# A change to a kernel

A Trainium2 kernel in Tile for eight cores. Each change is traced through the code before it is run; then its result is given, and at the end why.

## The inputs

From the reference program:

~~~python
D_MODEL = 1024
BATCH = 1
SEQ = 1024
DEPTH = 1
POOL_WINDOWS = (2, 4, 8, 16)
POOL_GROUPS = len(POOL_WINDOWS)
POOL_WIDTH = D_MODEL // 2
POOL_GROUP_DIM = POOL_WIDTH // POOL_GROUPS
HEAD_DIM = 64
N_Q_HEADS = D_MODEL // 128
N_KV_HEADS = 2
Q_PER_KV = N_Q_HEADS // N_KV_HEADS
ATTN_WIDTH = N_Q_HEADS * HEAD_DIM
KV_WIDTH = N_KV_HEADS * HEAD_DIM
WINDOW = 128
BLOCK = WINDOW
ROPE_THETA = 10000.0
N_BRANCHES = 2
IN_COLS = POOL_WIDTH + ATTN_WIDTH + 2 * KV_WIDTH + N_BRANCHES * D_MODEL
SPLITS = (POOL_WIDTH, POOL_WIDTH + ATTN_WIDTH, POOL_WIDTH + ATTN_WIDTH + KV_WIDTH,
          POOL_WIDTH + ATTN_WIDTH + 2 * KV_WIDTH)
N_GROUPS = 4
EXPERTS_PER_GROUP = 8
N_EXPERTS = N_GROUPS * EXPERTS_PER_GROUP
TOP_K = 2
D_EXPERT = D_MODEL // 2
MOE_BLOCK = 128
ALPHA = (2 * DEPTH) ** 0.25
BETA = (8 * DEPTH) ** -0.25
LN_EPS = 1e-5
kernel_name = "hybrid_pool_bandattn_hiermoe_encoder"
_drawn_inputs = setup_float32
def setup_float32(seed: int = 0) -> dict:
    key = jax.random.key(0)
    ks = jax.random.split(key, 24)
    n = jax.random.normal
    f32 = jnp.float32
    C = POOL_GROUP_DIM
    return {
        "x": n(ks[0], (BATCH, SEQ, D_MODEL), f32),
        "w_in": n(ks[1], (DEPTH, D_MODEL, IN_COLS), f32) * D_MODEL ** -0.5,
        "b_in": 0.02 * n(ks[2], (DEPTH, IN_COLS), f32),
        "w_pool_mix": n(ks[3], (DEPTH, POOL_GROUPS, C, C), f32) * C ** -0.5,
        "b_pool_mix": 0.02 * n(ks[4], (DEPTH, POOL_GROUPS, C), f32),
        "pool_scale": 1.0 + 0.1 * n(ks[5], (DEPTH, POOL_WIDTH), f32),
        "attn_sink": 0.5 * n(ks[6], (DEPTH, N_Q_HEADS), f32),
        "w_pool_br": n(ks[7], (DEPTH, POOL_WIDTH, D_MODEL), f32) * POOL_WIDTH ** -0.5,
        "w_attn_br": n(ks[8], (DEPTH, ATTN_WIDTH, D_MODEL), f32) * ATTN_WIDTH ** -0.5,
        "w_o": n(ks[9], (DEPTH, D_MODEL, D_MODEL), f32) * D_MODEL ** -0.5 * BETA,
        "ln1_g": 1.0 + 0.02 * n(ks[10], (DEPTH, D_MODEL), f32),
        "ln1_b": 0.02 * n(ks[11], (DEPTH, D_MODEL), f32),
        "w_router_group": n(ks[12], (DEPTH, D_MODEL, N_GROUPS), f32) * D_MODEL ** -0.5,
        "b_router_group": 0.01 * n(ks[13], (DEPTH, N_GROUPS), f32),
        "w_router_expert": n(ks[14], (DEPTH, D_MODEL, N_EXPERTS), f32) * D_MODEL ** -0.5,
        "b_router_expert": 0.01 * n(ks[15], (DEPTH, N_EXPERTS), f32),
        "w_gate": n(ks[16], (DEPTH, N_EXPERTS, D_MODEL, D_EXPERT), f32) * D_MODEL ** -0.5,
        "w_up": n(ks[17], (DEPTH, N_EXPERTS, D_MODEL, D_EXPERT), f32) * D_MODEL ** -0.5,
        "w_down": n(ks[18], (DEPTH, N_EXPERTS, D_EXPERT, D_MODEL), f32) * D_EXPERT ** -0.5 * BETA,
        "ln2_g": 1.0 + 0.02 * n(ks[19], (DEPTH, D_MODEL), f32),
        "ln2_b": 0.02 * n(ks[20], (DEPTH, D_MODEL), f32),
    }
def setup_float32(seed=0):
    import zlib
    import numpy as np
    out = dict(_drawn_inputs(seed))
    spreads = {}
    factors = {'b_in': 5.678,
     'b_pool_mix': 5.576,
     'attn_sink': 29.696,
     'b_router_group': 28.661,
     'b_router_expert': 23.646,
     'ln2_g': 8.05,
     'ln2_b': 8.368}
    for name, (base, spread) in spreads.items():
        noise = np.random.default_rng([zlib.crc32(name.encode()), seed]).standard_normal(out[name].shape)
        drawn = base * np.exp(spread * noise) if base else spread * noise
        out[name] = __import__('jax').numpy.asarray(drawn.astype(out[name].dtype))
    for name, factor in factors.items():
        out[name] = (out[name] * factor).astype(out[name].dtype)
    return out
def setup_inputs():
    return {k: jnp.asarray(v).astype(jnp.bfloat16) for k, v in setup_float32(0).items()}
~~~

## The kernel

This version passes the check below. Parts that the changes do not touch are left out, as marked.

~~~python
import numpy as np
import ml_dtypes
import concourse.bass as bass
import concourse.tile as tile
from concourse import mybir
from concourse.replica_groups import CoreAddress, get_dma_mask_from_physical, logical_to_physical_core_id
BF = mybir.dt.bfloat16
F32 = mybir.dt.float32
I32 = mybir.dt.int32
U32 = mybir.dt.uint32
ACT = mybir.ActivationFunctionType
ALU = mybir.AluOpType
AX = mybir.AxisListType
ALPHA = 2.0 ** 0.25
EPS = 1e-5
GRP = [list(range(8))]
CAPE = 192
CAPR = 96
NSLOT = 4 * CAPE
NB = NSLOT // 128
NR = 8 * CAPR
ALL3 = ("core_a", "core_b", "hbm")
def input_shard_spec():
    e = (None, ALL3, None, None)
    return {"w_gate": e, "w_up": e, "w_down": e}
def _tables():
    bf = ml_dtypes.bfloat16
    pos = np.arange(-128, 1152, dtype=np.float32)
    inv = (10000.0 ** (-np.arange(0, 64, 2, dtype=np.float32) / 64)).astype(np.float32)
    ang = (pos[:, None] * inv[None, :]).astype(np.float32)
    cs = np.concatenate([np.cos(ang), np.sin(ang)], axis=1).astype(np.float32)
    i = np.arange(128)
    mask = np.zeros((8, 128, 384), np.float32)
    mask[:, :, :128] = np.where(i[None, :] >= i[:, None], 0.0, -1e30)
    mask[:, :, 256:] = np.where(i[None, :] <= i[:, None], 0.0, -1e30)
    mask[0, :, :128] = -1e30
    mask[7, :, 256:] = -1e30
    own = np.zeros((8, 128, 4, 128), np.float32)
    halo = np.zeros((8, 16, 4, 128), np.float32)
    for c in range(8):
        for g, w in enumerate((2, 4, 8, 16)):
            for t in range(128):
                T = 128 * c + t
                lo, hi = max(T - w // 2, 0), min(T - w // 2 + w, 1024)
                for s in range(lo, hi):
                    r = s - 128 * c
                    if r < 0:
                        halo[c, r + 8, g, t] += 1.0 / (hi - lo)
                    elif r >= 128:
                        halo[c, 8 + r - 128, g, t] += 1.0 / (hi - lo)
                    else:
                        own[c, r, g, t] += 1.0 / (hi - lo)
                own[c, t, g, t] -= 1.0
    eb = np.zeros((8, 128, 4), np.float32)
    for c in range(8):
        eb[c] = 4 * c + np.arange(4)
    fx = np.zeros((128, 9 + 12), np.float32)
    fx[:, 0:9] = 4.0 * np.arange(9)
    fx[:, 10::2] = 4096.0
    ident = np.eye(128, dtype=np.float32)
    sel = np.zeros((14, 14, 128), np.float32)
    for r in range(14):
        sel[r, r] = 1.0
    upper = (i[:, None] < i[None, :]).astype(np.float32)
    iota = np.tile(np.arange(256, dtype=np.float32), (128, 1))
    tokc = np.zeros((128, 8, 4, 4), np.float32)
    tokc[:, :, :, 0] = i[:, None, None]
    tokc[:, :, :, 1] = 128.0 * np.arange(8)[None, :, None]
    tokc[:, :, :, 3] = (CAPR * np.arange(8) - 4096.0)[None, :, None]
    cb = np.concatenate([ident, upper, iota, tokc.reshape(128, 128)], axis=1)
    csw = cs.reshape(10, 128, 64)
    pf = np.zeros((8, 128, 196 + 21 + 128), np.float32)
    pb = np.zeros((8, 128, 896 + 512), np.float32)
    for c in range(8):
        pf[c, :, 0:192] = csw[c:c + 3].transpose(1, 0, 2).reshape(128, 192)
        pf[c, :, 192:196] = eb[c]
        pf[c, :, 196:217] = fx
        pf[c, :, 217:345] = ident
        pb[c, :, 0:384] = mask[c]
        pb[c, :, 384:896] = own[c].reshape(128, 512)
        pb[c, 0:16, 896:1408] = halo[c].reshape(16, 512)
    return pf, pb.astype(bf), cb.astype(bf), sel.reshape(14, 1792).astype(bf)
def kernel(tc, ins, outs):
    nc = tc.nc
    pf_np, pb_np, cb_np, sel_np = _tables()
    pf_d = nc.inline_tensor(pf_np, name="pf_tab")
    pb_d = nc.inline_tensor(pb_np, name="pb_tab")
    cb_d = nc.inline_tensor(cb_np, name="cb_tab")
    sel_d = nc.inline_tensor(sel_np, name="sel_tab")
    x = ins["x"]
    w_in = ins["w_in"][0]
    pid = nc.sync.partition_id()
    lpid = bass_max0(nc, pid)
    rpid = bass_min7(nc, pid)
    from contextlib import ExitStack
    with ExitStack() as st:
        pc = st.enter_context(tc.sbuf_pool(name="const", bufs=1))
        pw = st.enter_context(tc.sbuf_pool(name="wts", bufs=1))
        pk = st.enter_context(tc.sbuf_pool(name="work", bufs=1))
        pp = st.enter_context(tc.psum_pool(name="ps", bufs=8))
        dp = st.enter_context(tc.tile_pool(name="dram", bufs=1, space=bass.MemoryType.DRAM))
        def bank(dt=F32):
            n = 512 if dt == F32 else 1024
            return pp.tile([128, n], dt, name="bank")
        x1b = pk.tile([128, 1024], BF, name="x1b")
        xa1 = pk.tile([128, 1024], F32, name="xa1")
        keep = pk
        mix = ExitStack()
        pk = mix.enter_context(tc.sbuf_pool(name="mixer", bufs=1))
# ... lines 110 to 112 left out
        def bulk(out, in_, after=None):
            i = nc.sync.dma_start(out=out, in_=in_)
            if chain:
                tc.add_manual_dep(i.ins, chain[-1].ins.name, mybir.DependencyInfo(mybir.DependencyClass.NoSync, mybir.DependencyReason.DATA), reason="load order")
            if len(chain) >= 4:
                tc.add_manual_dep(i.ins, chain[-4].ins.name, mybir.DependencyInfo(mybir.DependencyClass.Sync, mybir.DependencyReason.DATA), reason="load pacing")
            if after is not None:
                tc.add_manual_dep(i.ins, getattr(after, "ins", after).name, mybir.DependencyInfo(mybir.DependencyClass.Sync, mybir.DependencyReason.DATA), reason="load after")
            chain.append(i)
        xr = pk.tile([128, 3, 1024], BF, name="xr")
        nc.sync.dma_start(out=xr[:, 1], in_=x[0, bass.ds(pid * 128, 128), :])
        nc.sync.dma_start(out=xr[:, 0], in_=x[0, bass.ds(lpid * 128, 128), :])
        nc.sync.dma_start(out=xr[:, 2], in_=x[0, bass.ds(rpid * 128, 128), :])
        cb = pc.tile([128, 640], BF, name="cb")
        nc.scalar.dma_start(out=cb[:], in_=cb_d[:, :])
        ident, upper, iota, tokc = cb[:, 0:128], cb[:, 128:256], cb[:, 256:512], cb[:, 512:640]
        wA = pw.tile([128, 8, 768], BF, name="wA")
        wP = pw.tile([128, 8, 512], BF, name="wP")
        wGp = [pw.tile([128, 16, 512], BF, name=f"wG{i}") for i in range(2)]
        wG = [wGp[0][:, 0:8], wGp[0][:, 8:16], wGp[1][:, 0:8], wGp[1][:, 8:16]]
        kview = lambda a, c0, c1: a[:, c0:c1].rearrange("(k p) f -> p k f", p=128)
        for h in range(2):
            bulk(wA[:, 4 * h:4 * h + 4], kview(w_in[512 * h:512 * h + 512], 512, 1280))
        sel = pc.tile([14, 1792], BF, name="sel")
        nc.scalar.dma_start(out=sel[:], in_=sel_d[:, :])
        rows = pc.tile([14, 512], BF, name="rows")
        nc.vector.memset(rows[:], 0.0)
        nc.scalar.dma_start(out=rows[0:1, :], in_=ins["b_in"][0:1, 512:1024])
        nc.scalar.dma_start(out=rows[1:2, 0:256], in_=ins["b_in"][0:1, 1024:1280])
        nc.scalar.dma_start(out=rows[2:6, :], in_=ins["b_in"][0, 1280:3328].rearrange("(r f) -> r f", f=512))
        for i, n in enumerate(("ln1_g", "ln1_b", "ln2_g", "ln2_b")):
            nc.scalar.dma_start(out=rows[6 + 2 * i:8 + 2 * i, :], in_=ins[n][0].rearrange("(r f) -> r f", f=512))
        pf = pc.tile([128, 345], F32, name="pf")
        nc.sync.dma_start(out=pf[:], in_=pf_d[bass.ds(pid, 1), :, :].rearrange("b p f -> p (b f)"))
        cs = pf[:, 0:192].rearrange("p (b f) -> p b f", b=3)
        eb, fx, idf = pf[:, 192:196], pf[:, 196:217], pf[:, 217:345]
        pbt = pc.tile([128, 1408], BF, name="pbt")
        nc.sync.dma_start(out=pbt[:], in_=pb_d[bass.ds(pid, 1), :, :].rearrange("b p f -> p (b f)"))
        mask, pown, phal = pbt[:, 0:384], pbt[:, 384:896], pbt[0:16, 896:1408]
        sink = pc.tile([128, 8], BF, name="sink")
        nc.scalar.dma_start(out=sink[:], in_=ins["attn_sink"][0:1, :].to_broadcast([128, 8]))
        sinkf = pc.tile([128, 8], F32, name="sinkf")
        nc.vector.tensor_copy(sinkf[:], sink[:])
        bulk(wP[:], kview(w_in, 0, 512))
        bulk(wG[0], kview(w_in, 1280, 1792))
        wmix = pw.tile([128, 4, 128], BF, name="wmix")
        bulk(wmix[:], ins["w_pool_mix"][0].rearrange("g c d -> c g d"))
        bmix = pc.tile([4, 128], BF, name="bmix")
        nc.scalar.dma_start(out=bmix[:], in_=ins["b_pool_mix"][0])
        psc = pc.tile([4, 128], BF, name="psc")
        nc.scalar.dma_start(out=psc[:], in_=ins["pool_scale"][0].rearrange("(g d) -> g d", g=4))
        bulk(wG[1], kview(w_in, 1792, 2304))
        wpb = pw.tile([128, 4, 1024], BF, name="wpb")
        bulk(wpb[:], ins["w_pool_br"][0].rearrange("(k p) f -> p k f", p=128))
        wrb = pc.tile([128, 8, 36], BF, name="wrb")
        bulk(wrb[:, :, 0:4], ins["w_router_group"][0].rearrange("(k p) f -> p k f", p=128))
        bulk(wrb[:, :, 4:36], ins["w_router_expert"][0].rearrange("(k p) f -> p k f", p=128))
        brb = pc.tile([1, 36], BF, name="brb")
        nc.scalar.dma_start(out=brb[:, 0:4], in_=ins["b_router_group"][0:1, :])
        nc.scalar.dma_start(out=brb[:, 4:36], in_=ins["b_router_expert"][0:1, :])
        for i in (2, 3):
            bulk(wG[i], kview(w_in, 1280 + 512 * i, 1792 + 512 * i))
        wab = pw.tile([128, 4, 1024], BF, name="wab")
        bulk(wab[:], ins["w_attn_br"][0].rearrange("(k p) f -> p k f", p=128))
        wo = pw.tile([128, 8, 1024], BF, name="wo")
        for h in range(2):
            bulk(wo[:, 4 * h:4 * h + 4], ins["w_o"][0][512 * h:512 * h + 512].rearrange("(k p) f -> p k f", p=128))
        xd = dp.tile([1024, 1024], BF, name="xd")
        ysd = dp.tile([NR, 1024], BF, name="ysd")
        zt = pc.tile([128, 256], BF, name="zt")
        nc.gpsimd.memset(zt[:], 0.0)
        def after(a, b, sync=False):
            cls = mybir.DependencyClass.Sync if sync else mybir.DependencyClass.NoSync
            tc.add_manual_dep(getattr(a, "ins", a), b.ins.name, mybir.DependencyInfo(cls, mybir.DependencyReason.DATA), reason="order")
        ones1 = pc.tile([1, 128], BF, name="ones1")
        nc.vector.memset(ones1[:], 1.0)
        ones1f = pc.tile([1, 128], F32, name="ones1f")
        nc.vector.memset(ones1f[:], 1.0)
        onesf = pc.tile([128, 128], F32, name="onesf")
        nc.gpsimd.memset(onesf[:], 1.0)
        onesb = pc.tile([128, 128], BF, name="onesb")
        nc.vector.memset(onesb[:], 1.0)
        eg, eu, ed = [], [], []
        def ealloc(e):
            t = pw.tile([128, 16, 512], BF, name=f"egu{e}", tag=("egu0", "egu1", "wG0", "wG1")[e])
            eg.append(t[:, 0:8])
            eu.append(t[:, 8:16])
            ed.append(pw.tile([128, 4, 1024], BF, name=f"ed{e}", tag=("ed0", "ed1", "wP", "wab")[e]))
        ealloc(0)
        ealloc(1)
        def load_gu(e, after=None, part=range(4)):
            for c in part:
                h = c // 2
                kk = slice(4 * h, 4 * h + 4)
                w, n = ((eg, "w_gate"), (eu, "w_up"))[c % 2]
                bulk(w[e][:, kk], ins[n][0, e, 512 * h:512 * h + 512].rearrange("(k p) f -> p k f", p=128), after)
        def load_d(e, after=None):
            for h in range(2):
                bulk(ed[e][:, 2 * h:2 * h + 2], ins["w_down"][0, e, 256 * h:256 * h + 256].rearrange("(k p) f -> p k f", p=128), after)
        load_gu(0)
        load_d(0)
        load_gu(1)
        PEO = tc.manual_schedule(engines={mybir.EngineType.PE})
        PEO.__enter__()
        warm = bank()
        for i in range(30):
            nc.tensor.matmul(warm[:, 0:128], lhsT=onesb[:], rhs=onesb[:], start=True, stop=True)
        xT = {}
        def xtrans(b):
            ps = bank(BF)
            for k in range(8):
                nc.tensor.transpose(ps[:, 128 * k:128 * k + 128], xr[:, b, 128 * k:128 * k + 128], ident)
            t = pk.tile([128, 8, 128], BF, name=f"xT{b}")
            nc.vector.tensor_copy(t[:].rearrange("p k f -> p (k f)"), ps[:])
            xT[b] = t
        for b in (1, 0, 2):
            xtrans(b)
        xTh = pk.tile([128, 8, 16], BF, name="xTh")
        nc.gpsimd.tensor_copy(xTh[:, :, 0:8], xT[0][:, :, 120:128])
        nc.gpsimd.tensor_copy(xTh[:, :, 8:16], xT[2][:, :, 0:8])
        xa = pk.tile([128, 1024], F32, name="xa")
        nc.gpsimd.tensor_scalar(xa[:], xr[:, 1], ALPHA, None, op0=ALU.mult)
        def proj(out, lhs, w, n, boff=None, ks=range(8)):
            for k in ks:
                nc.tensor.matmul(out, lhsT=lhs[:, k], rhs=w[:, k], start=(k == 0), stop=(k == 7 and boff is None))
            if boff is not None and 7 in ks:
                nc.tensor.matmul(out, lhsT=sel[:, 128 * boff:128 * boff + 128], rhs=rows[:, 0:n], start=False, stop=True)
        psq = bank()
        pskv = [bank(), bank(), bank()]
        for ks in (range(0, 4), range(4, 8)):
            for b in range(3):
                proj(pskv[b][:, 0:256], xT[b][:], wA[:, :, 512:768], 256, 1, ks)
            proj(psq[:, 0:512], xT[1][:], wA[:, :, 0:512], 512, 0, ks)
        qr = pk.tile([128, 4, 2, 64], BF, name="qr")
        kr = pk.tile([128, 3, 2, 64], BF, name="kr")
        vv = pk.tile([128, 3, 128], BF, name="vv")
        def rope(src, b, H):
            cosb = cs[:, b, 0:32].unsqueeze(1).to_broadcast([128, 2 * H, 32])
            sinb = cs[:, b, 32:64].unsqueeze(1).to_broadcast([128, 2 * H, 32])
            a = p2.tile([128, H, 2, 32], F32, name=f"ra{H}") if H == 2 else pk.tile([128, H, 2, 32], F32, name=f"ra{H}")
            s = p2.tile([128, H, 2, 32], F32, name=f"rs{H}") if H == 2 else pk.tile([128, H, 2, 32], F32, name=f"rs{H}")
            src2 = src.rearrange("p (h r) -> p h r", r=32)
            nc.vector.tensor_tensor(a[:].rearrange("p h t r -> p (h t) r"), src2, cosb, op=ALU.mult)
            nc.vector.tensor_tensor(s[:].rearrange("p h t r -> p (h t) r"), src2, sinb, op=ALU.mult)
            return a, s
        for b in range(3):
            a, s = rope(pskv[b][:, 0:128], b, 2)
# ... lines 260 to 271 left out
        ub = pk.tile([128, 512], BF, name="ub")
        nc.scalar.copy(ub[:], pu[:])
        ps = bank(BF)
        for b in range(3):
            nc.tensor.transpose(ps[:, 128 * b:128 * b + 128], kr[:, b].rearrange("p v d -> p (v d)"), ident)
        kT = pk.tile([128, 384], BF, name="kT")
        nc.vector.tensor_copy(kT[:], ps[:, 0:384])
        ps = bank(BF)
        for j in range(4):
            nc.tensor.transpose(ps[:, 128 * j:128 * j + 128], qr[:, j].rearrange("p v d -> p (v d)"), ident)
        qT = pk.tile([128, 4, 128], BF, name="qT")
        nc.vector.tensor_copy(qT[:].rearrange("p j t -> p (j t)"), ps[:, 0:512])
        mx = pk.tile([128, 8], F32, name="mx")
        nmx = pk.tile([128, 8], F32, name="nmx")
        lsum = pk.tile([128, 8], F32, name="lsum")
        P = {}
        def score(h):
            v, j = h // 4, h % 4
            ps = bank()
            nc.tensor.matmul(ps[:, 0:384], lhsT=qT[64 * v:64 * v + 64, j], rhs=kT[64 * v:64 * v + 64, :], start=True, stop=True)
            sm = p2.tile([128, 384], F32, name="sm")
            nc.vector.tensor_tensor_reduce(out=sm[:], in0=ps[:, 0:384], in1=mask, scale=0.125, scalar=sinkf[:, h:h + 1],
                                           op0=ALU.add, op1=ALU.max, accum_out=mx[:, h:h + 1])
            nc.gpsimd.tensor_scalar(nmx[:, h:h + 1], mx[:, h:h + 1], -1.0, None, op0=ALU.mult)
            pb = p4.tile([128, 384], BF, name="P")
            nc.scalar.activation(pb[:], sm[:], ACT.Exp, bias=nmx[:, h:h + 1], scale=1.0, accum_out=lsum[:, h:h + 1])
            P[h] = pb
        PTs = {}
        def ptrans(h):
            ps = bank(BF)
            for b in range(3):
                nc.tensor.transpose(ps[:, 128 * b:128 * b + 128], P[h][:, 128 * b:128 * b + 128], ident)
            PT = p2.tile([128, 384], BF, name="PT")
            if h % 2:
                nc.scalar.copy(PT[:], ps[:, 0:384])
            else:
                nc.vector.tensor_copy(PT[:], ps[:, 0:384])
            PTs[h] = PT
        def pv(h):
            v = h // 4
            for b in range(3):
                nc.tensor.matmul(po[:, 64 * h:64 * h + 64], lhsT=PTs[h][:, 128 * b:128 * b + 128], rhs=vv[:, b, 64 * v:64 * v + 64],
                                 start=(b == 0), stop=(b == 2))
        gt = pk.tile([128, 4, 512], BF, name="gt")
        def gate(i):
            ps = bank()
            proj(ps[:], xT[1][:], wG[i], 512, 2 + i)
            nc.scalar.activation(gt[:, i], ps[:], ACT.Tanh, scale=0.5)
        po = bank()
        score(0)
# ... lines 322 to 324 left out
        uh = pk.tile([16, 512], BF, name="uh")
# ... lines 326 to 329 left out
        for g in range(4):
            gs = slice(128 * g, 128 * g + 128)
            nc.tensor.matmul(pq[:, gs], lhsT=ub[:, gs], rhs=pown[:, gs], start=True, stop=False)
            nc.tensor.matmul(pq[:, gs], lhsT=uh[:, gs], rhs=phal[:, gs], start=False, stop=True)
        pT = pk.tile([128, 512], BF, name="pT")
# ... lines 335 to 343 left out
        bsT = pk.tile([128, 80], F32, name="bsT")
# ... lines 345 to 348 left out
        br = pc.tile([1, 36], F32, name="br")
# ... lines 350 to 354 left out
        mT = pk.tile([128, 4, 128], BF, name="mT")
# ... lines 356 to 365 left out
        a0 = pk.tile([128, 1024], BF, name="a0", tag="xT0")
        a1 = pk.tile([128, 1024], BF, name="a1", tag="xT2")
        def branch(lhs, w, dst, gi, h):
            hs = slice(512 * h, 512 * h + 512)
            ps = bank()
            for k in range(4):
                nc.tensor.matmul(ps[:], lhsT=lhs[:, k], rhs=w[:, k, hs], start=(k == 0), stop=(k == 3))
            nc.vector.scalar_tensor_tensor(dst[:, hs], in0=gt[:, gi], scalar=1.0, in1=ps[:], op0=ALU.add, op1=ALU.mult)
# ... lines 374 to 388 left out
        gW = keep.tile([128, 8, 72], F32, name="gW")
# ... lines 390 to 394 left out
        es = pk.tile([128, 8], F32, name="es")
# ... lines 396 to 398 left out
        rl = pk.tile([128, 8], F32, name="rl")
        nc.vector.reciprocal(rl[:], lsum[:])
        ob = pk.tile([128, 8, 64], BF, name="ob")
# ... lines 402 to 406 left out
        rc = pk.tile([128, 72], F32, name="rc")
        nc.scalar.copy(rc[:], pcc[:, 0:72])
        ps = bank(BF)
# ... lines 410 to 412 left out
        oT = pk.tile([128, 4, 128], BF, name="oT")
        nc.vector.tensor_copy(oT[:].rearrange("p k t -> p (k t)"), ps[:, 0:512])
        mgT = pk.tile([128, 8, 128], BF, name="mgT")
        def merge(h):
            ps = bank()
            for k in range(4):
                ks = slice(512 * h + 128 * k, 512 * h + 128 * k + 128)
                nc.tensor.matmul(ps[:, 128 * k:128 * k + 128], lhsT=a0[:, ks], rhs=ident, start=True, stop=False)
                nc.tensor.matmul(ps[:, 128 * k:128 * k + 128], lhsT=a1[:, ks], rhs=ident, start=False, stop=True)
            mv_ = mgT[:, 4 * h:4 * h + 4].rearrange("p k t -> p (k t)")
            nc.vector.tensor_copy(mv_[:, 0:256], ps[:, 0:256])
            nc.scalar.copy(mv_[:, 256:512], ps[:, 256:512])
# ... lines 425 to 427 left out
        merge(1)
        def bcast(row):
            o = []
            for h in range(2):
                ps = bank()
                nc.tensor.matmul(ps[:], lhsT=sel[:, 128 * (6 + 2 * row + h):128 * (7 + 2 * row + h)], rhs=rows[:], start=True, stop=True)
                o.append(ps)
            return o
        def ln_stats(p2, xp, stt):
            mv = p2.tile([128, 2], F32, name="mv")
            nc.vector.bn_aggr(mv[:], stt[:].rearrange("p a b -> p (a b)"))
            ve = p2.tile([128, 1], F32, name="ve")
            nc.gpsimd.tensor_scalar(ve[:], mv[:, 1:2], EPS, None, op0=ALU.add)
            rs = p2.tile([128, 1], F32, name="rs")
            nc.gpsimd.tensor_tensor(rs[:], ve[:], mhalf[:], op=ALU.pow)
            return mv, rs
        mhalf = pc.tile([128, 1], F32, name="mhalf")
        nc.vector.memset(mhalf[:], -0.5)
        xp = pk.tile([128, 1024], F32, name="xp")
        stt = p2.tile([128, 2, 6], F32, name="bst")
        pso = [bank(), bank()]
        pl = bank()
        xpT = pk.tile([128, 8, 128], F32, name="xpT", tag="xr")
        def wo_mm(h, ks):
            hs = slice(512 * h, 512 * h + 512)
            for k in ks:
                nc.tensor.matmul(pso[h][:], lhsT=mgT[:, k], rhs=wo[:, k, hs], start=(k == 0), stop=(k == 7))
            if 7 in ks:
                nc.vector.scalar_tensor_tensor(xp[:, hs], in0=pso[h][:], scalar=0.5, in1=xa[:, hs], op0=ALU.mult, op1=ALU.add)
                nc.vector.bn_stats(stt[:, h], xp[:, hs])
        def rt_T(h):
            ps = bank()
            for k in range(4):
                ks = 512 * h + 128 * k
                nc.tensor.transpose(ps[:, 128 * k:128 * k + 128], xp[:, ks:ks + 128], idf)
            xv = xpT[:, 4 * h:4 * h + 4].rearrange("p k t -> p (k t)")
            nc.scalar.copy(xv[:, 0:256], ps[:, 0:256])
            nc.vector.tensor_copy(xv[:, 256:512], ps[:, 256:512])
        def rt_L(h):
            for k in range(4 * h, 4 * h + 4):
                nc.tensor.matmul(pl[:, 0:36], lhsT=xpT[:, k], rhs=gW[:, k, 0:36], start=(k == 0), stop=(k == 7))
        wo_mm(0, range(8))
        wo_mm(1, range(0, 5))
        with tc.high_priority(offset=40):
# ... lines 472 to 474 left out
        with tc.high_priority(offset=40):
            rt_T(1)
        G = bcast(0)
        Bb = bcast(1)
        rt_L(1)
        mv, rs = ln_stats(p2, xp, stt)
        nrs = p2.tile([128, 1], F32, name="nrs")
        nc.gpsimd.tensor_scalar(nrs[:], rs[:], -1.0, None, op0=ALU.mult)
        lg0 = pk.tile([128, 36], F32, name="lg0")
        lg = keep.tile([128, 36], F32, name="lg")
        with tc.high_priority():
            nc.vector.scalar_tensor_tensor(lg0[:], in0=rc[:, 0:36], scalar=mv[:, 0:1], in1=pl[:, 0:36], op0=ALU.mult, op1=ALU.subtract)
            nc.vector.scalar_tensor_tensor(lg[:], in0=lg0[:], scalar=nrs[:], in1=rc[:, 36:72], op0=ALU.mult, op1=ALU.add)
            gpad = keep.tile([128, 8], F32, name="gpad")
            nc.gpsimd.memset(gpad[:], -3e38)
            nc.vector.tensor_copy(gpad[:, 0:4], lg[:, 0:4])
            gm = keep.tile([128, 8], F32, name="gm")
            nc.vector.max(gm[:], gpad[:])
            gi_ = keep.tile([128, 8], U32, name="gidx")
            nc.vector.max_index(gi_[:], gm[:], gpad[:])
            gif = keep.tile([128, 1], F32, name="gif")
            nc.vector.tensor_copy(gif[:], gi_[:, 0:1])
            pen = keep.tile([128, 4], F32, name="pen")
            nc.vector.tensor_scalar(pen[:], iota[:, 0:4], gif[:], -1e30, op0=ALU.not_equal, op1=ALU.mult)
            el = keep.tile([128, 4, 8], F32, name="el")
            nc.vector.tensor_tensor(el[:], lg[:, 4:36].rearrange("p (g e) -> p g e", g=4), pen[:].unsqueeze(2).to_broadcast([128, 4, 8]), op=ALU.add)
            elf = el[:].rearrange("p g e -> p (g e)")
            tv = keep.tile([128, 8], F32, name="tv")
            nc.vector.max(tv[:], elf)
            ti = keep.tile([128, 8], U32, name="ti")
            nc.vector.max_index(ti[:], tv[:], elf)
            eid = keep.tile([128, 2], F32, name="eid")
            eid_i = nc.vector.tensor_copy(eid[:], ti[:, 0:2])
        tmp = pk.tile([128, 1024], F32, name="lntmp", tag="gt")
# ... lines 509 to 521 left out
        def x_ag(h):
            hs = slice(512 * h, 512 * h + 512)
            with tc.collective(replica_groups=GRP, shared_outs=[xd[:, hs]], sems=1, stream=f"x{h}") as cc:
                (rx,) = cc.sems
                inc = cc.remote_dma_broadcast_einops(xd[:, hs], x1b[:, hs], remote_sem=rx, repeat="R p f -> S (R p) f")
                t = cc.last_trigger
                cc.wait_inc(rx, inc, acquire=[xd[:, hs]])
            return t
        x_ag(0)
        aeid = keep.tile([128, 8, 2], F32, name="aeid")
        with tc.collective(replica_groups=GRP, shared_outs=[aeid[:]], sems=1, stream="i") as cc:
            (ri,) = cc.sems
            inc = cc.remote_dma_broadcast_einops(aeid[:], eid[:], remote_sem=ri, repeat="R p f -> S p R f")
            cc.wait_inc(ri, inc, acquire=[aeid[:]])
        x_trig = x_ag(1)
        PEO.__exit__(None, None, None)
        ealloc(2)
        ealloc(3)
        ysz = ysd[:].rearrange("(p i) f -> p i f", p=128)
        def zfill(i, after=None):
            bulk(ysz[:, 3 * i:3 * i + 3].rearrange("p i (c f) -> p (i c) f", f=256), zt[:].unsqueeze(1).to_broadcast([128, 12, 256]), after)
        load_d(1, x_trig)
        zfill(0)
        mix.close()
        pk = st.enter_context(tc.sbuf_pool(name="moe", bufs=1, reuse_waits="tile"))
        p2 = st.enter_context(tc.sbuf_pool(name="moe2", bufs=2, reuse_waits="tile"))
        PEO = tc.manual_schedule(engines={mybir.EngineType.PE})
        PEO.__enter__()
        ngm = pk.tile([128, 1], F32, name="ngm")
        nc.gpsimd.tensor_scalar(ngm[:], gm[:, 0:1], -1.0, None, op0=ALU.mult)
        gex = pk.tile([128, 4], F32, name="gex")
        gs_ = pk.tile([128, 1], F32, name="gsum")
        nc.scalar.activation(gex[:], lg[:, 0:4], ACT.Exp, bias=ngm[:], scale=1.0, accum_out=gs_[:])
        wk = pk.tile([128, 2], F32, name="wk")
        d1 = pk.tile([128, 1], F32, name="d1")
        nc.gpsimd.tensor_tensor(d1[:], tv[:, 1:2], tv[:, 0:1], op=ALU.subtract)
        ex = pk.tile([128, 1], F32, name="ex")
        nc.scalar.activation(ex[:], d1[:], ACT.Exp)
        den = pk.tile([128, 1], F32, name="den")
# ... lines 561 to 564 left out
        cm = pk.tile([128, 3, 8], BF, name="cm")
        nc.gpsimd.memset(cm[:], 0.0)
        cor = pk.tile([128, 2], F32, name="cor")
        ge = pk.tile([128, 2, 9], F32, name="ge")
# ... lines 569 to 575 left out
        rp = pk.tile([128, 2, 8], F32, name="rp")
        nc.vector.tensor_tensor(rp[:], cm[:, 1:3], pr[:, 0:16].rearrange("p (a b) -> p a b", a=2), op=ALU.mult)
        rk = pk.tile([128, 2], F32, name="rk")
        nc.vector.tensor_reduce(rk[:], rp[:], axis=AX.X, op=ALU.add)
        rov = pk.tile([128, 2], F32, name="rov")
# ... lines 581 to 584 left out
        m0 = pk.tile([128, 8, 4], F32, name="m0")
        m1 = pk.tile([128, 8, 4], F32, name="m1")
        mmp = pk.tile([128, 15, 4], BF, name="mmp")
        nc.gpsimd.memset(mmp[:], 0.0)
        cc01 = pk.tile([128, 3, 8], BF, name="cc01")
        nc.gpsimd.memset(cc01[:], 0.0)
        inf = pk.tile([128, 8, 4, 4], BF, name="infb")
# ... lines 592 to 599 left out
        cf = pk.tile([128, 2, 8], F32, name="cf")
# ... lines 601 to 611 left out
        for t in range(8):
            nc.tensor.matmul(pcnt[:, 0:4], lhsT=onesb[:], rhs=mm[:, t], start=(t == 0), stop=(t == 7))
        posm = pk.tile([128, 8, 4], F32, name="posm")
        posmf = posm[:].rearrange("p t e -> p (t e)")
        nc.vector.tensor_scalar(posmf, mmf, -8192.0, 8192.0, op0=ALU.mult, op1=ALU.add)
        nc.vector.tensor_tensor(posmf, posmf, pp_[:, 0:32], op=ALU.add)
        tp = pk.tile([128, 2, 8], F32, name="tp")
        tpf = tp[:].rearrange("p a b -> p (a b)")
        nc.vector.tensor_scalar(tpf, pt_[:, 0:16], CAPR - 0.5, 4096.0, op0=ALU.is_gt, op1=ALU.mult)
        nc.vector.tensor_tensor(tpf, tpf, pt_[:, 0:16], op=ALU.add)
        nc.vector.tensor_tensor(m0[:], m0[:], tp[:, 0].unsqueeze(2).to_broadcast([128, 8, 4]), op=ALU.mult)
        nc.vector.tensor_tensor(m1[:], m1[:], tp[:, 1].unsqueeze(2).to_broadcast([128, 8, 4]), op=ALU.mult)
        nc.vector.tensor_tensor(inf[:, :, :, 2], m0[:], m1[:], op=ALU.add)
        cnt = pk.tile([128, 4], I32, name="cnt")
        nc.vector.tensor_scalar(cnt[:], pcnt[:, 0:4], float(CAPE), 1.0, op0=ALU.min, op1=ALU.max)
        xTs = pw.tile([128, 8, NSLOT], BF, name="xTs", tag="wA")
        xg4 = pw.tile([128, 4, 1024], BF, name="xg4", tag="wpb")
        yT = pk.tile([128, 8, NSLOT], BF, name="yT")
        pi = bank()
        piv = pi[:, 0:24].rearrange("p (b c) -> p b c", b=6)
        sf = pk.tile([128, 6, 2], F32, name="sf")
        ix = pk.tile([128, 6, 2], I32, name="ix")
        ixc = fx[:, 9:21].rearrange("p (b c) -> p b c", b=6)
        gat = []
        def slots(e):
            oh = []
            for t in range(8):
                o = p2.tile([128, CAPE], BF, name=f"oh{t}")
                nc.vector.tensor_scalar(o[:], iota[:, 0:CAPE], posm[:, t, e:e + 1], None, op0=ALU.is_equal)
                oh.append(o)
            b0 = 3 * (e // 2)
# ... lines 643 to 645 left out
            for b in ((b0,) if e % 2 == 0 else (b0 + 1, b0 + 2)):
                nc.vector.tensor_reduce(sf[:, b], piv[:, b].rearrange("p (o s) -> p o s", s=2), axis=AX.X, op=ALU.add)
                nc.vector.tensor_tensor(ix[:, b], sf[:, b], ixc[:, b], op=ALU.add)
        def gather(b):
            gat.append(nc.gpsimd.indirect_dma_start(out=xg4[:, b % 4], out_offset=None, in_=xd[:],
                                                    in_offset=bass.IndirectOffsetOnAxis(ap=ix[:, b, 0:1], axis=0)))
        def xload(b):
            for h, cp in ((0, nc.vector.tensor_copy), (1, nc.scalar.copy)):
                ps = bank(BF)
                for k in range(4 * h, 4 * h + 4):
                    nc.tensor.transpose(ps[:, 128 * (k % 4):128 * (k % 4) + 128], xg4[:, b % 4, 128 * k:128 * k + 128], ident)
                cp(xTs[:, 4 * h:4 * h + 4, 128 * b:128 * b + 128], ps[:, 0:512].rearrange("p (k t) -> p k t", k=4))
        for e in range(4):
# ... lines 659 to 662 left out
        load_gu(2, gat[2], range(0, 2))
        nreg = [nc.tensor.value_load(cnt[0:1, e:e + 1], min_val=1, max_val=CAPE) for e in range(4)]
        shp = [nc.tensor.shape_register(e) for e in range(4)]
        nc.tensor.move_shape(shp, [[(1, n)] for n in nreg])
        def dyn(ap, e, k):
            return ap if k == 0 else ap.shape_from_register(shp[e])
        hTs = {}
        sc = []
        def gateup(e):
            es_ = slice(CAPE * e, CAPE * e + CAPE)
            hT = p2.tile([128, 4, CAPE], BF, name="hT")
            hTs[e] = hT
            for m in range(4):
                pg, pu_ = bank(), bank()
                for w, dst in ((eg, pg), (eu, pu_)):
                    for k in range(8):
                        nc.tensor.matmul(dyn(dst[:, 0:CAPE], e, k), lhsT=w[e][:, k, 128 * m:128 * m + 128],
                                         rhs=dyn(xTs[:, k, es_], e, k), start=(k == 0), stop=(k == 7))
                th = p2.tile([128, CAPE], F32, name="th")
                nc.scalar.activation(th[:], pg[:, 0:CAPE], ACT.Tanh, scale=0.5)
                nc.vector.scalar_tensor_tensor(th[:], in0=th[:], scalar=1.0, in1=pg[:, 0:CAPE], op0=ALU.add, op1=ALU.mult)
                nc.vector.tensor_tensor(hT[:, m], th[:], pu_[:, 0:CAPE], op=ALU.mult)
        def down(e):
            es_ = slice(CAPE * e, CAPE * e + CAPE)
            for dd in range(4):
                ps = bank()
                pv_ = ps[:].rearrange("p (a n) -> p a n", a=2)
                for a in range(2):
                    d = 2 * dd + a
                    for k in range(4):
                        nc.tensor.matmul(dyn(pv_[:, a, 0:CAPE], e, k), lhsT=ed[e][:, k, 128 * d:128 * d + 128],
                                         rhs=dyn(hTs[e][:, k, :], e, k), start=(k == 0), stop=(k == 3))
                if dd % 2:
                    nc.vector.tensor_copy(yT[:, 2 * dd:2 * dd + 2, es_], pv_[:, :, 0:CAPE])
                else:
                    nc.scalar.copy(yT[:, 2 * dd:2 * dd + 2, es_], pv_[:, :, 0:CAPE])
        def back(b):
            yb = p2.tile([128, 1024], BF, name="yb")[:] if b < 2 else xg4[:, b % 4]
            for h, cp in ((0, nc.vector.tensor_copy), (1, nc.scalar.copy)):
                ps = bank(BF)
                for k in range(4 * h, 4 * h + 4):
                    nc.tensor.transpose(ps[:, 128 * (k % 4):128 * (k % 4) + 128], yT[:, k, 128 * b:128 * b + 128], ident)
                cp(yb[:, 512 * h:512 * h + 512], ps[:, 0:512])
            i = nc.gpsimd.indirect_dma_start(out=ysd[:], out_offset=bass.IndirectOffsetOnAxis(ap=ix[:, b, 1:2], axis=0), in_=yb, in_offset=None,
                                         bounds_check=NR - 1, oob_is_err=False)
            for o in sc:
                tc.declare_no_dep(i.ins, o.ins, reason="the blocks hold different rows")
            sc.append(i)
        xload(0)
        xload(1)
        gather(4)
        gather(5)
        load_gu(2, None, range(2, 4))
        load_d(2)
        load_gu(3)
        load_d(3)
        nri = pk.tile([128, NR], F32, name="nri")
        nc.gpsimd.iota(nri[:], [[1, NR]], base=0, channel_multiplier=0, allow_small_or_imprecise_dtypes=True)
        st0 = pk.tile([128, NR], BF, name="st0")
        st1 = pk.tile([128, NR], BF, name="st1")
        nc.vector.tensor_scalar(st0[:], nri[:], rk[:, 0:1], wk[:, 0:1], op0=ALU.is_equal, op1=ALU.mult)
        nc.vector.tensor_scalar(st1[:], nri[:], rk[:, 1:2], wk[:, 1:2], op0=ALU.is_equal, op1=ALU.mult)
        nc.vector.tensor_tensor(st0[:], st0[:], st1[:], op=ALU.add)
        gateup(0)
        xload(2)
        gateup(1)
        down(0)
        xload(3)
        xload(4)
        down(1)
        back(0)
        gateup(2)
        back(1)
        back(2)
        xload(5)
        down(2)
        gateup(3)
        back(3)
        S = pk.tile([CAPR, 8, 128], BF, name="S")
        ps = bank(BF)
        for r in range(8):
            nc.tensor.transpose(ps[0:CAPR, 128 * r:128 * r + 128], st0[:, CAPR * r:CAPR * r + CAPR], ident)
        nc.scalar.copy(S[:].rearrange("p r t -> p (r t)"), ps[0:CAPR, :])
        down(3)
        back(4)
        back(5)
        G = bcast(2)
        Bb = bcast(3)
        rec = pw.tile([CAPR, 8, 1024], BF, name="rec", tag="wo")
        xp2 = pk.tile([128, 1024], F32, name="xp2")
        stt = p2.tile([128, 2, 6], F32, name="bst")
        warm = bank()
        for i in range(36):
            nc.tensor.matmul(warm[:], lhsT=ident, rhs=eg[3][:, i % 8], start=True, stop=True)
        with tc.collective(replica_groups=GRP, shared_outs=[rec[:]], sems=2, stream="y") as cc:
            incs = []
            for h in range(2):
                hs = slice(512 * h, 512 * h + 512)
                incs.append(cc.remote_dma_broadcast_einops(rec[:, :, hs], ysd[:, hs], remote_sem=cc.sems[h], rearrange="R (S p) f -> S p R f"))
                for o in sc:
                    after(cc.last_trigger, o, sync=True)
            for h in range(2):
                hs = slice(512 * h, 512 * h + 512)
                cc.wait_inc(cc.sems[h], incs[h], acquire=[rec[:, :, hs]])
        for h in range(2):
            hs = slice(512 * h, 512 * h + 512)
            ps = bank()
            for r in range(8):
                nc.tensor.matmul(ps[:], lhsT=S[:, r], rhs=rec[:, r, hs], start=(r == 0), stop=(r == 7))
            nc.vector.tensor_tensor(xp2[:, hs], ps[:], xa1[:, hs], op=ALU.add)
            nc.vector.bn_stats(stt[:, h], xp2[:, hs])
        PEO.__exit__(None, None, None)
        fo = pk.tile([128, 1024], BF, name="fo")
        mv, rs = ln_stats(p2, xp2, stt)
        tmp = pk.tile([128, 1024], F32, name="lntmp", tag="nri2")
        for h in range(2):
            hs = slice(512 * h, 512 * h + 512)
            nc.vector.scalar_tensor_tensor(tmp[:, hs], in0=xp2[:, hs], scalar=mv[:, 0:1], in1=G[h][:], op0=ALU.subtract, op1=ALU.mult)
        for h in range(2):
            hs = slice(512 * h, 512 * h + 512)
            nc.vector.scalar_tensor_tensor(fo[:, hs], in0=tmp[:, hs], scalar=rs[:], in1=Bb[h][:], op0=ALU.mult, op1=ALU.add)
        fin = pw.tile([128, 8, 1024], BF, name="fin", tag="egu0")
        with tc.collective(replica_groups=GRP, shared_outs=[fin[:]], sems=1, stream="o") as cc:
            for arm in tc.SwitchCoreId([mybir.EngineType.Pool, mybir.EngineType.SP]):
                me = arm.logical % 8
                to = logical_to_physical_core_id(arm.logical - me, arm.node_id_4)
                adr = CoreAddress.from_physical(to)
                mask = get_dma_mask_from_physical(arm.pa.phys, to)
                cc.remote_dma(fin[:, me], fo[:], remote_sem=cc.sems[0], pid=adr.pnc, routing_id=adr.rid, dma_engine_mask=mask)
                if me == 0:
                    base = arm.logical - me
                    n = sum(bin(get_dma_mask_from_physical(logical_to_physical_core_id(base + r, arm.node_id_4), to)).count("1") for r in range(8))
                    cc.wait_inc(cc.sems[0], n, acquire=[fin[:]])
                    nc.sync.dma_start(out=outs[0][0].rearrange("(r p) f -> p r f", p=128), in_=fin[:])
def bass_max0(nc, pid):
    return nc.s_assert_within(pid - (pid > 0), 0, 7, skip_runtime_bounds_check_because="pid is 0..7 and the result is clamped")
def bass_min7(nc, pid):
    return nc.s_assert_within(pid + (pid < 7), 0, 7, skip_runtime_bounds_check_because="pid is 0..7 and the result is clamped")
~~~

## The check

Each version is built for the chip and then run in the instruction-level simulator with its race detector on. The run must end, and the outputs must be finite and agree with the reference within bounds. A version can fail by a data race, a semaphore race, a deadlock, NaN or inf, wrong values, a read of memory that it has not written, or a refusal by the build. The simulator fills memory that was never written with NaN and refuses most reads of bytes that still belong to an earlier tile. Tile gives a tile its slot at its first write; tiles of one tag take their slots in the order in which the code first writes them, while other ready work may be reordered; a deadlock over slots is found when the kernel is built.

## Change 1, to the kernel above

~~~diff
--- before.py
+++ after.py
@@ -19,10 +19,8 @@
 NSLOT = 4 * CAPE
 NB = NSLOT // 128
 NR = 8 * CAPR
-ALL3 = ("core_a", "core_b", "hbm")
 def input_shard_spec():
-    e = (None, ALL3, None, None)
-    return {"w_gate": e, "w_up": e, "w_down": e}
+    return {}
 def _tables():
     bf = ml_dtypes.bfloat16
     pos = np.arange(-128, 1152, dtype=np.float32)
@@ -69,13 +67,14 @@
     tokc[:, :, :, 3] = (CAPR * np.arange(8) - 4096.0)[None, :, None]
     cb = np.concatenate([ident, upper, iota, tokc.reshape(128, 128)], axis=1)
     csw = cs.reshape(10, 128, 64)
-    pf = np.zeros((8, 128, 196 + 21 + 128), np.float32)
+    pf = np.zeros((8, 128, 196 + 21 + 128 + 8), np.float32)
     pb = np.zeros((8, 128, 896 + 512), np.float32)
     for c in range(8):
         pf[c, :, 0:192] = csw[c:c + 3].transpose(1, 0, 2).reshape(128, 192)
         pf[c, :, 192:196] = eb[c]
         pf[c, :, 196:217] = fx
         pf[c, :, 217:345] = ident
+        pf[c, :, 345:353] = np.arange(8) < c
         pb[c, :, 0:384] = mask[c]
         pb[c, :, 384:896] = own[c].reshape(128, 512)
         pb[c, 0:16, 896:1408] = halo[c].reshape(16, 512)
@@ -142,10 +141,10 @@
         nc.scalar.dma_start(out=rows[2:6, :], in_=ins["b_in"][0, 1280:3328].rearrange("(r f) -> r f", f=512))
         for i, n in enumerate(("ln1_g", "ln1_b", "ln2_g", "ln2_b")):
             nc.scalar.dma_start(out=rows[6 + 2 * i:8 + 2 * i, :], in_=ins[n][0].rearrange("(r f) -> r f", f=512))
-        pf = pc.tile([128, 345], F32, name="pf")
+        pf = pc.tile([128, 353], F32, name="pf")
         nc.sync.dma_start(out=pf[:], in_=pf_d[bass.ds(pid, 1), :, :].rearrange("b p f -> p (b f)"))
         cs = pf[:, 0:192].rearrange("p (b f) -> p b f", b=3)
-        eb, fx, idf = pf[:, 192:196], pf[:, 196:217], pf[:, 217:345]
+        eb, fx, idf, ltile = pf[:, 192:196], pf[:, 196:217], pf[:, 217:345], pf[:, 345:353]
         pbt = pc.tile([128, 1408], BF, name="pbt")
         nc.sync.dma_start(out=pbt[:], in_=pb_d[bass.ds(pid, 1), :, :].rearrange("b p f -> p (b f)"))
         mask, pown, phal = pbt[:, 0:384], pbt[:, 384:896], pbt[0:16, 896:1408]
@@ -205,10 +204,10 @@
                 h = c // 2
                 kk = slice(4 * h, 4 * h + 4)
                 w, n = ((eg, "w_gate"), (eu, "w_up"))[c % 2]
-                bulk(w[e][:, kk], ins[n][0, e, 512 * h:512 * h + 512].rearrange("(k p) f -> p k f", p=128), after)
+                bulk(w[e][:, kk], ins[n][0, bass.ds(pid * 4 + e, 1), 512 * h:512 * h + 512].rearrange("o (k p) f -> p (o k) f", p=128), after)
         def load_d(e, after=None):
             for h in range(2):
-                bulk(ed[e][:, 2 * h:2 * h + 2], ins["w_down"][0, e, 256 * h:256 * h + 256].rearrange("(k p) f -> p k f", p=128), after)
+                bulk(ed[e][:, 2 * h:2 * h + 2], ins["w_down"][0, bass.ds(pid * 4 + e, 1), 256 * h:256 * h + 256].rearrange("o (k p) f -> p (o k) f", p=128), after)
         load_gu(0)
         load_d(0)
         load_gu(1)
@@ -731,6 +730,43 @@
         xload(4)
         down(1)
         back(0)
+        io32 = iota[:, 0:32]
+        oa = pk.tile([128, 2, 8, 32], BF, name="oa")
+        for k in range(2):
+            nc.vector.tensor_tensor(oa[:, k], aeid[:, :, k:k + 1].to_broadcast([128, 8, 32]), io32.unsqueeze(1).to_broadcast([128, 8, 32]), op=ALU.is_equal)
+        nc.vector.tensor_tensor(oa[:, 0], oa[:, 0], oa[:, 1], op=ALU.add)
+        oo = pk.tile([128, 2, 32], F32, name="oo")
+        nc.vector.tensor_tensor(oo[:], eid[:].unsqueeze(2).to_broadcast([128, 2, 32]), io32.unsqueeze(1).to_broadcast([128, 2, 32]), op=ALU.is_equal)
+        os_ = pk.tile([128, 32], BF, name="os_")
+        nc.vector.tensor_tensor(os_[:], oo[:, 0], oo[:, 1], op=ALU.add)
+        pct = bank()
+        nc.tensor.matmul(pct[:, 0:256], lhsT=onesb[:], rhs=oa[:, 0].rearrange("p t e -> p (t e)"), start=True, stop=True)
+        nc.tensor.matmul(pct[:, 256:288], lhsT=upper, rhs=os_[:], start=True, stop=True)
+        ctl = pk.tile([128, 8, 32], F32, name="ctl")
+        nc.vector.tensor_tensor(ctl[:], pct[:, 0:256].rearrange("p (t e) -> p t e", t=8), ltile.unsqueeze(2).to_broadcast([128, 8, 32]), op=ALU.mult)
+        pos_ = pk.tile([128, 32], F32, name="pos_")
+        nc.vector.tensor_reduce(pos_[:], ctl[:].rearrange("p t e -> p e t"), axis=AX.X, op=ALU.add)
+        nc.vector.tensor_tensor(pos_[:], pos_[:], pct[:, 256:288], op=ALU.add)
+        epm = pk.tile([128, 2, 32], F32, name="epm")
+        nc.vector.tensor_tensor(epm[:], oo[:], pos_[:].unsqueeze(1).to_broadcast([128, 2, 32]), op=ALU.mult)
+        ep_ = pk.tile([128, 2], F32, name="ep_")
+        nc.vector.tensor_reduce(ep_[:], epm[:], axis=AX.X, op=ALU.add)
+        nc.vector.tensor_scalar(ep_[:], ep_[:], CAPE - 0.5, None, op0=ALU.is_gt)
+        nc.vector.tensor_tensor(ep_[:], ep_[:], rov[:], op=ALU.max)
+        nc.vector.tensor_scalar(ep_[:], ep_[:], 1.0, None, op0=ALU.min)
+        wd2 = pk.tile([128, 2], F32, name="wd2")
+        nc.vector.tensor_tensor(wd2[:], ep_[:], wk[:], op=ALU.mult)
+        Wd = pk.tile([128, 32], F32, name="Wd")
+        nc.vector.tensor_scalar(Wd[:], oo[:, 0], wd2[:, 0:1], None, op0=ALU.mult)
+        nc.vector.scalar_tensor_tensor(Wd[:], in0=oo[:, 1], scalar=wd2[:, 1:2], in1=Wd[:], op0=ALU.mult, op1=ALU.add)
+        nz = pk.tile([128, 32], BF, name="nz")
+        nc.vector.tensor_scalar(nz[:], Wd[:], 0.0, None, op0=ALU.is_gt)
+        nc.tensor.matmul(pct[:, 288:320], lhsT=onesb[:], rhs=nz[:], start=True, stop=True)
+        fl = pk.tile([1, 33], I32, name="fl")
+        nc.vector.tensor_copy(fl[:, 0:32], pct[0:1, 288:320])
+        flf = pk.tile([1, 1], F32, name="flf")
+        nc.vector.tensor_reduce(flf[:], pct[0:1, 288:320], axis=AX.X, op=ALU.add)
+        nc.vector.tensor_copy(fl[:, 32:33], flf[:])
         gateup(2)
         back(1)
         back(2)
@@ -746,8 +782,6 @@
         down(3)
         back(4)
         back(5)
-        G = bcast(2)
-        Bb = bcast(3)
         rec = pw.tile([CAPR, 8, 1024], BF, name="rec", tag="wo")
         xp2 = pk.tile([128, 1024], F32, name="xp2")
         stt = p2.tile([128, 2, 6], F32, name="bst")
@@ -764,6 +798,44 @@
             for h in range(2):
                 hs = slice(512 * h, 512 * h + 512)
                 cc.wait_inc(cc.sems[h], incs[h], acquire=[rec[:, :, hs]])
+        xg_ = pw.tile([128, 16, 512], BF, name="xgu", tag="egu0")
+        xd_ = pw.tile([128, 4, 1024], BF, name="xdn", tag="ed0")
+        xs_ = pw.tile([128, 6144], BF, name="xscr", tag="wA")
+        xo = xs_[:, 0:1024].rearrange("p (k t) -> p k t", k=8)
+        hb = xs_[:, 1024:1536]
+        hx = xs_[:, 1536:2048].rearrange("p (k t) -> p k t", k=4)
+        th = xs_[:, 2048:3072].bitcast(F32)
+        wcol = pk.tile([128, 1], F32, name="wcol")
+        ndrop = nc.values_load(fl[0:1, 32:33], min_val=0, max_val=256)
+        with tc.If(ndrop > 0):
+            ps = bank(BF)
+            for k in range(8):
+                nc.tensor.transpose(ps[:, 128 * k:128 * k + 128], x1b[:, 128 * k:128 * k + 128], ident)
+            nc.vector.tensor_copy(xo.rearrange("p k t -> p (k t)"), ps[:])
+            with tc.For_i(0, 32) as ei:
+                fe = nc.values_load(fl[0:1, bass.ds(ei, 1)], min_val=0, max_val=128)
+                with tc.If(fe > 0):
+                    for q, n in enumerate(("w_gate", "w_up")):
+                        nc.sync.dma_start(out=xg_[:, 8 * q:8 * q + 8], in_=ins[n][0, bass.ds(ei, 1)].rearrange("o (k p) f -> p (o k) f", p=128))
+                    nc.sync.dma_start(out=xd_[:], in_=ins["w_down"][0, bass.ds(ei, 1)].rearrange("o (k p) f -> p (o k) f", p=128))
+                    nc.vector.tensor_copy(wcol[:], Wd[:, bass.ds(ei, 1)])
+                    pg, pu_ = bank(), bank()
+                    for q, dst in enumerate((pg, pu_)):
+                        for k in range(8):
+                            nc.tensor.matmul(dst[:], lhsT=xo[:, k], rhs=xg_[:, 8 * q + k], start=(k == 0), stop=(k == 7))
+                    nc.scalar.activation(th, pg[:], ACT.Tanh, scale=0.5)
+                    nc.vector.scalar_tensor_tensor(th, in0=th, scalar=1.0, in1=pg[:], op0=ALU.add, op1=ALU.mult)
+                    nc.vector.tensor_tensor(hb, th, pu_[:], op=ALU.mult)
+                    ps = bank(BF)
+                    for k in range(4):
+                        nc.tensor.transpose(ps[:, 128 * k:128 * k + 128], hb[:, 128 * k:128 * k + 128], ident)
+                    nc.vector.tensor_copy(hx.rearrange("p k t -> p (k t)"), ps[:, 0:512])
+                    for h in range(2):
+                        ps = bank()
+                        for k in range(4):
+                            nc.tensor.matmul(ps[:], lhsT=hx[:, k], rhs=xd_[:, k, 512 * h:512 * h + 512], start=(k == 0), stop=(k == 3))
+                        hs = slice(512 * h, 512 * h + 512)
+                        nc.vector.scalar_tensor_tensor(xa1[:, hs], in0=ps[:], scalar=wcol[:], in1=xa1[:, hs], op0=ALU.mult, op1=ALU.add)
         for h in range(2):
             hs = slice(512 * h, 512 * h + 512)
             ps = bank()
@@ -771,6 +843,8 @@
                 nc.tensor.matmul(ps[:], lhsT=S[:, r], rhs=rec[:, r, hs], start=(r == 0), stop=(r == 7))
             nc.vector.tensor_tensor(xp2[:, hs], ps[:], xa1[:, hs], op=ALU.add)
             nc.vector.bn_stats(stt[:, h], xp2[:, hs])
+        G = bcast(2)
+        Bb = bcast(3)
         PEO.__exit__(None, None, None)
         fo = pk.tile([128, 1024], BF, name="fo")
         mv, rs = ln_stats(p2, xp2, stt)
~~~

### Trace

1. The diff, hunk by hunk.
 - `input_shard_spec` returns `{}` and `ALL3` goes, so the expert weights are whole on each core.
 - `pf` grows from 345 to 353 columns; the last eight hold `np.arange(8) < c`, named `ltile`.
 - `load_gu` and `load_d` index expert `pid * 4 + e`.
 - After `back(0)`: a drop count (`oa`, `oo`, `os_`, `ctl`, `pos_`, `epm`, `ep_`, `wd2`, `Wd`, `nz`, `fl`, `flf`) and one bank, `pct`.
 - `bcast(2)` and `bcast(3)` move behind the final sums.
 - After collective "y": `xg_` (tag `egu0`), `xd_` (`ed0`), `xs_` (`wA`), `wcol`, and an `If` around a 32-trip `For_i` that adds into `xa1`.

2. Weight indexing. With pid 0, e 0 the slice is expert 0; pid 3, e 2 gives 14; pid 7, e 3 gives 31, the last of 32. `eb[c] = 4 * c + np.arange(4)` names the same experts. The view "o (k p) f -> p (o k) f" has o = 1; 512 rows give k = 4, matching `w[e][:, kk]` of [128, 4, 512]. For `w_down`, 256 rows give k = 2, matching `ed[e][:, 2*h:2*h+2]`. `pid` comes from `nc.sync.partition_id()` and `bulk` issues on `nc.sync`, so the register belongs to the right engine. No printed line uses `ALL3` afterwards.

3. The table. 196 + 21 + 128 + 8 = 353, equal to the new tile. The host fills 345:353 and the one DMA brings the whole row, so `ltile` is written under that name before use.

4. Are the operands of the count ready? `aeid` and `eid` are in `keep`, which outlives `mix.close()`, and `aeid` is acquired by collective "i". `wk` and `rov` are finished in left-out lines (561-564, 581-584), and `st0` already reads `wk` above the new block. `iota` is bf16 holding 0 to 255 exactly. Comparing an fp32 id with it is exact.

5. Numbers of the count. The all-ones matmul puts per-tile expert counts in `pct[:, 0:256]`; `upper` gives strictly earlier tokens of the own tile in 256:288. `ltile` keeps tiles below c: for core 0 none, for core 3 tiles 0 to 2, for core 7 seven tiles. `pos_` is thus the global zero-based rank, and `CAPE - 0.5` marks ranks 192 and up. `rov` joins by max and is clamped to 1. Whether the owner's left-out numbering ranks alike cannot be read, but the global token order is the natural one in `tokc` as well.

6. Can `start=True` spoil `pct`? The Trainium skill's PSUM page says the flag clears written-bits of the bank, not data. The three matmuls write columns 0:256, 256:288, 288:320, each alone and none accumulating, so earlier columns stay readable. The third waits on `nz`, which follows the vector reads of the earlier columns. Tile orders the two engines per bank. Each vector instruction takes at most one PSUM input: `ctl` with `ltile`, `pos_` with `pct`.

7. Could PE order deadlock on slots here? Under `manual_schedule` PE waits at the `nz` matmul for vector work fed by `pct`, `rov`, `wk` and `ltile`. None of these needs `gateup(2)` or later. `pct` frees after the copy to `fl` and the reduce to `flf`; seven other slots remain. The cycle does not form.

8. `fl` is [1, 33] int32: 0:32 from the PSUM row, 32 from `flf`. All 33 are written before either load. Bounds: a column counts at most 128 tokens, the sum at most 256; both match the declared maxima.

9. Space, in bytes per partition. `wts` 136192; `const` about 13520 with the widened `pf`; `work` about 8970. In `moe`: `yT` 12288, `nri` 3072, `st0`/`st1` 3072, `S` 2048, `xp2` 4096, `fo` 2048, `lntmp` 4096, older small tiles about 1300, new tiles 1024+256+64+1024+128+256+8+8+128+64+132+4+4 = 3100. `moe2` about 14980. The total is near 208770 against about 208 KiB. This closes with about 4 KiB, apart from small left-out tiles and padding.

10. Reused tags. `xg_` is 16 x 512, as `egu0`; its old holder is last read in `gateup(0)`. `xd_` follows `ed[0]`, last read in `down(0)`. `xs_` is 6144 elements, exactly `xTs`, last read in `gateup(3)`. Inside `xs_`, `xo` 0:1024, `hb` 1024:1536, `hx` 1536:2048, `th` 2048:3072 (512 fp32) do not overlap.

11. `fin` also takes `egu0`. Might a peer write core 0's `fin` while core 0 still loads `xg_`? `shared_outs=[fin[:]]` gives the slot under the collective, whose ready signals the peers wait for, and that slot comes after `xg_`'s last access. If the branch is not taken, the slot is merely idle.

12. The loop by hand. Trip 0: if `fe` is 0, all is skipped. A trip taken loads gate into 0:8 and up into 8:16, copies column `ei` of `Wd`, forms two 512-column banks, transposes four 128-blocks, and writes two halves of `xa1`. Trip 31 reads expert 31 and `fl` column 31. Between trips the default back edge is a full barrier, so the next loads cannot overtake PE's reads. `xo` is written above the loop. The bank tiles in the body are `pg`, `pu_` and three `ps`, below eight.

13. The value. The block forms (tanh + 1) * g * u, as `gateup` does, and both paths scale by `wk`, so the factor is the same. `xa1` is summed before the final `tensor_tensor` into `xp2`, so Tile's read-after-write covers it. With no drops the sum is unchanged.

14. The moved `bcast` calls take four banks after the two sums; their readers stand after `PEO.__exit__`. The `warm` bank and sum banks are free by then, so eight suffice.

15. Weighing. No certain fault is found. The riskiest new access is the first write of `xg_` inside nested `If`/`For_i` in a slot that `fin` takes next; the release and the collective's slot order close it. Residual risk lies in how the builder treats control flow under manual PE order and in the thin space margin. The forecast is a pass.

Verdict before the run: it passes the check (chance of passing: 69 in 100).

### Result

The version passed the check.

## Why change 1 passed

A near version deadlocked:

~~~text
concourse.bass_interp.DeadlockException: Deadlock detected!
Tile bank_1908 (needed by I-1907, BassTileConditionalBlock from kernel.py::812) is waiting for a slot of tag 'bank' (without tag= or offset=, a tile's tag is its name) of pool 'ps' (bufs=8); only 4 of that tag's slots are held (by bank_1834, bank_1836, bank_1838, bank_1840), but this control-flow block can't start until as many are free as its body uses.
If the tiles on a line above must be live at the same time, raise bufs= for their tag or give some of them another tag.
[cut]
~~~

From that version to this one:

~~~diff
--- before.py
+++ after.py
@@ -783,6 +783,4 @@
         back(4)
         back(5)
-        G = bcast(2)
-        Bb = bcast(3)
         rec = pw.tile([CAPR, 8, 1024], BF, name="rec", tag="wo")
         xp2 = pk.tile([128, 1024], F32, name="xp2")
@@ -846,4 +844,6 @@
             nc.vector.tensor_tensor(xp2[:, hs], ps[:], xa1[:, hs], op=ALU.add)
             nc.vector.bn_stats(stt[:, h], xp2[:, hs])
+        G = bcast(2)
+        Bb = bcast(3)
         PEO.__exit__(None, None, None)
         fo = pk.tile([128, 1024], BF, name="fo")
~~~

The two versions differ in the PSUM slots held across `with tc.If(ndrop > 0):`. The pool `ps` has 8 bufs, all under the tag `bank`. As written, the block makes six `bank()` tiles: the `ps` that feeds `xo`, then `pg`, `pu_`, the `ps` that feeds `hx`, and one `ps` for each of the two `h` trips.

The rule comes from the message: the block "can't start until as many are free as its body uses". In the near version `G = bcast(2)` and `Bb = bcast(3)` stand before the block. Each call returns two banks, and their readers are the last `scalar_tensor_tensor` lines after it, which also need the sums that follow the block.

Four slots are therefore held and four are free. The block waits for slots whose holders are released only after the block. The message names four holders, bank_1834 to bank_1840. They are the banks of `G` and `Bb`: those four are first written before the block and read only after it, so they are held at its entry, and the message counts no other holder.

In the passing version both calls follow the final sums, so no bank that is live across the block remains in the printed lines. `pct` ends with the copy into `fl` and the reduce into `flf`, and `warm` has no reader. The number the builder charges for the body is not printed; the near run shows only that four free slots were too few.

On a chip. No chip run of this version is shown, and a pass in the simulator leaves that open.

The trace in hindsight. Step 14 sees the moved calls but asks only whether banks are free after the sums; it does not ask what the old position held across the `If`. Step 12 comes closest. Its "`pg`, `pu_` and three `ps`" is right for the loop body, five tiles, but the whole `If` has six with the transpose bank of `xo`, and the figure is set against eight bufs instead of the slots free at entry. The space sum in step 9 recounts to about 208780 bytes.

The pass settles the build doubts of step 15: manual PE order with control flow, and the space margin. Step 5's match with the owner's numbering and step 13's `wk` factor rest partly on left-out lines. Whether `ndrop` exceeded 0 is not printed; the taken branch is not known to have run.

To carry over. When a conditional block that allocates PSUM tiles is added to a Tile kernel, count the slots its whole body uses and compare them with those free at entry, subtracting every tile written before the block and read after it.
